# A change to a kernel

A Trainium2 kernel in raw Bass. Each change is traced through the code before it is run; then its result is given, and at the end why.

## The inputs

From the reference program:

~~~python
D_MODEL = 1024
BATCH = 1
SEQ = 128
DEPTH = 1
DEC_BATCH = 1
DEC_SEQ = 512
PAST_LEN = 128
GRID_W = 64
N_HEADS = 8
QK_DIM = 64
V_DIM = 2 * QK_DIM
QK_COLS = N_HEADS * 2 * QK_DIM
V_COLS = N_HEADS * V_DIM
AXIS_DIM = QK_DIM // 2
ROPE_BASE = 10000.0
CONV_W = D_MODEL
CONV_K = 3
N_GROUPS = 4
EXPERTS_PER_GROUP = 4
N_EXPERTS = N_GROUPS * EXPERTS_PER_GROUP
TOP_K = 2
D_EXPERT = 512
Q_BLOCK = 128
IN_COLS = 3 * CONV_W + 2 * QK_COLS + V_COLS + 2 * D_MODEL
EPS = 1e-6
kernel_name = "hybrid_diffusion_conv_diffattn_hmoe_step"
_drawn_inputs = setup_inputs
def setup_inputs(seed: int = 0) -> dict:
    key = jax.random.key(seed)
    ks = jax.random.split(key, 32)
    f32 = jnp.float32
    def nrm(k, shape, scale=1.0):
        return jax.random.normal(k, shape, f32) * scale
    d = D_MODEL
    return {
        "x_prompt": nrm(ks[0], (BATCH, SEQ, d)),
        "x_sample": nrm(ks[1], (DEC_BATCH, DEC_SEQ, d)),
        "cache_k": nrm(ks[2], (DEC_BATCH, DEPTH, PAST_LEN, N_HEADS, 2, QK_DIM)),
        "cache_v": nrm(ks[3], (DEC_BATCH, DEPTH, PAST_LEN, N_HEADS, V_DIM)),
        "c": nrm(ks[4], (DEC_BATCH, d)),
        "c_ctx": nrm(ks[5], (d,)),
        "w_ada": nrm(ks[6], (DEPTH, d, 6 * d), d ** -0.5),
        "b_ada": nrm(ks[7], (DEPTH, 6 * d), 0.02),
        "norm1_g": 1.0 + nrm(ks[8], (DEPTH, d), 0.02),
        "w_in": nrm(ks[9], (DEPTH, d, IN_COLS), d ** -0.5),
        "conv_w": nrm(ks[10], (DEPTH, CONV_K, CONV_W), CONV_K ** -0.5),
        "w_conv_out": nrm(ks[11], (DEPTH, CONV_W, d), CONV_W ** -0.5),
        "q_norm_g": 1.0 + nrm(ks[12], (DEPTH, QK_DIM), 0.02),
        "k_norm_g": 1.0 + nrm(ks[13], (DEPTH, QK_DIM), 0.02),
        "lambda_q1": nrm(ks[14], (DEPTH, QK_DIM), 0.1),
        "lambda_k1": nrm(ks[15], (DEPTH, QK_DIM), 0.1),
        "lambda_q2": nrm(ks[16], (DEPTH, QK_DIM), 0.1),
        "lambda_k2": nrm(ks[17], (DEPTH, QK_DIM), 0.1),
        "subln_g": 1.0 + nrm(ks[18], (DEPTH, V_DIM), 0.02),
        "w_attn_out": nrm(ks[19], (DEPTH, V_COLS, d), V_COLS ** -0.5),
        "w_o": nrm(ks[20], (DEPTH, d, d), d ** -0.5),
        "norm2_g": 1.0 + nrm(ks[21], (DEPTH, d), 0.02),
        "w_grp": nrm(ks[22], (DEPTH, d, N_GROUPS), d ** -0.5),
        "b_grp": nrm(ks[23], (DEPTH, N_GROUPS), 0.01),
        "w_exp": nrm(ks[24], (DEPTH, d, N_EXPERTS), d ** -0.5),
        "b_exp": nrm(ks[25], (DEPTH, N_EXPERTS), 0.01),
        "w1": nrm(ks[26], (DEPTH, N_EXPERTS, d, D_EXPERT), d ** -0.5),
        "w3": nrm(ks[27], (DEPTH, N_EXPERTS, d, D_EXPERT), d ** -0.5),
        "w2": nrm(ks[28], (DEPTH, N_EXPERTS, D_EXPERT, d), D_EXPERT ** -0.5),
    }
def setup_inputs(seed=0):
    import zlib
    import numpy as np
    out = dict(_drawn_inputs(seed))
    spreads = {}
    factors = {'q_norm_g': 6.288,
     'k_norm_g': 2.826,
     'lambda_q1': 8.0,
     'lambda_q2': 4.457,
     'lambda_k2': 3.253,
     'subln_g': 13.319,
     'b_grp': 15.51,
     'b_exp': 14.283,
     'cache_k': 8.0,
     'cache_v': 8.0,
     'norm2_g': 3.943}
    for name, (base, spread) in spreads.items():
        noise = np.random.default_rng([zlib.crc32(name.encode()), seed]).standard_normal(out[name].shape)
        drawn = base * np.exp(spread * noise) if base else spread * noise
        out[name] = __import__('jax').numpy.asarray(drawn.astype(out[name].dtype))
    for name, factor in factors.items():
        out[name] = (out[name] * factor).astype(out[name].dtype)
    return out
~~~

## The kernel

This version passes the check below. Parts that the changes do not touch are left out, as marked.

~~~python
import math
from contextlib import ExitStack
import numpy as np
import concourse.bass as bass
from concourse import mybir
P = 128
D = 1024
N_LAT = 512
N_CTX = 128
T = N_LAT + N_CTX
NT = T // P
CTX = NT - 1
KT = D // P
# ... lines 14 to 20 left out
EXPERTS = 16
# ... lines 22 to 26 left out
CHUNKS = T // SLOTS
# ... lines 28 to 32 left out
LANE = 64
LAST_PAIR = 5
ADA_PAIRS = [(0, 2), (1, 3), (4, 5), (6, 7), (8, 9), (10, 11)]
# ... lines 36 to 79 left out
def psum_jobs():
    def xT(k):
        return ("xT", k, "dve" if k % 2 == 0 else "act")
    jobs = [("ada", 0, "act"), xT(1), ("adaT", 0, "dve"), xT(0), xT(3), ("ada", 1, "act"), xT(2), ("adaT", 1, "dve")]
    jobs += [xT(k) for k in (5, 4, 7, 6)]
    for g in range(GROUPS):
        for z in range(2 * NT):
            paired = g == 0 and z == NT
            if paired:
                jobs.append(("ada", 2, "act"))
            jobs.append(("qk", 2 * NT * g + z, "dve"))
            if z:
                jobs.append(("qkT", 2 * NT * g + z - 1, "act"))
            if paired:
                jobs.append(("adaT", 2, "dve"))
        jobs += [("ada", 3 + g, "act"), ("qkT", 2 * NT * g + 2 * NT - 1, "act"), ("adaT", 3 + g, "dve"), ("kcT", g, "act")]
# ... lines 96 to 108 stand in the diff
EMPTIED = []
_count = {"dve": 0, "act": 0}
for _, _, _who in JOBS:
    _count[_who] += 1
    EMPTIED.append((_who, _count[_who]))
CHUNK_LIST = weight_chunks()
CHUNK = {name: n for n, name in enumerate(CHUNK_LIST)}
# ... lines 116 to 126 left out
def build(nc, io):
    f32, i32, u32 = mybir.dt.float32, mybir.dt.int32, mybir.dt.uint32
    ALU, ACT, AX = mybir.AluOpType, mybir.ActivationFunctionType, mybir.AxisListType.X
    mult, add, sub = ALU.mult, ALU.add, ALU.subtract
    with ExitStack() as ctx:
        def sb(name, cols, dt=f32, rows=P):
            return ctx.enter_context(nc.sbuf_tensor(name, [rows, cols], dt))
        def sem(name):
            return ctx.enter_context(nc.semaphore(name))
        ring = sb("weight_ring", W_SLOTS * CH)
        x_sb = sb("x", NT * D)
        cols = sb("cols", COLS)
        rows = sb("rows", ROWS)
        mod = sb("mod", 96)
        rwts = sb("router_weights", KT * 20)
        ident = sb("ident", P)
# ... lines 143 to 147 left out
        stat = sb("stat", 5 * NT)
# ... lines 149 to 159 left out
        idx_lat = sb("slot_rows_lat", EXPERTS * CHUNKS, u32)
        ramp80 = ramp[:, 0:EXPERTS * CHUNKS]
        idx_ctx = sb("slot_rows_ctx", EXPERTS * CHUNKS, u32)
# ... lines 163 to 175 left out
        Z = 10240
        def at(off, n, rows_=P):
            return arena[0:rows_, off:off + n]
# ... lines 179 to 195 left out
        late_psum, late_T_psum, late_rows_psum = psum_at(1536), psum_at(3072), psum_at(3072)
# ... lines 197 to 201 left out
        to = at(Z + 5120, KT * T).rearrange("p (s k t) -> p s k t", s=4, k=4)
# ... lines 203 to 208 left out
        mod2 = at(0, 4096).rearrange("p (s v n) -> p s v n", s=2, v=2)
        h2 = at(Z + 5120, NT * D).rearrange("p (i n) -> p i n", i=NT)
        x2T = at(Z, KT * T).rearrange("p (i k t) -> p i k t", i=NT, k=KT)
        rw_fold = at(4096, 2 * KT * 20).rearrange("p (v k n) -> p v k n", v=2, k=KT)
        r_part, r_bias = at(4416, 40), at(4456, 40)
        rt = [at(Z + 14336 + 200 * i, 200) for i in range(NT)]
        desc16 = at(Z + 15336, 16)
# ... lines 216 to 222 stand in the diff
        lanes_c = hots[:, 0:KT * LANE].rearrange("p (k l) -> p k l", l=LANE)
        hot_homes = [hots[:, 512:768], ropeS[:, 0:256], ropeS[:, 256:512], ropeC[:, 256:512], at(Z + 3584, 2 * SLOTS)]
# ... lines 225 to 227 left out
        xgT = at(4096, 1024).rearrange("p (k s) -> p k s", k=KT)
# ... lines 229 to 239 left out
        late_slot = [slot[1].rearrange("p (k n) -> p k n", k=KT), slot[3].rearrange("p (k n) -> p k n", k=KT)]
# ... lines 241 to 244 left out
        def col(name):
            return cols[:, COL[name][0]:COL[name][0] + COL[name][1]]
        def row(name):
            return rows[:, ROW[name][0]:ROW[name][0] + ROW[name][1]]
        rows_dram, h2_dram = io["rows_scratch"], io["h2_scratch"]
# ... lines 250 to 262 left out
        s_job = sem("psum_job_done")
# ... lines 264 to 268 left out
        s_late, s_late_rows, s_lateT = sem("late_ada_done"), sem("late_rows_copied"), sem("late_rows_transposed")
        s_late_mod, s_late_packT, s_late_out = sem("late_rowpack_ready"), sem("late_rowpack_transposed"), sem("late_rows_stored")
        s_late_copied, s_late_read = sem("late_rowpackT_copied"), sem("late_sums_read")
# ... lines 272 to 284 left out
        s_g1rows, s_m2rows, s_g2rows = sem("gate1_rows"), sem("mod2_rows"), sem("gate2_rows")
# ... lines 286 to 290 left out
        s_rowsTp, s_rbias, s_rbias_read = sem("rows_transposed"), sem("router_bias_summed"), sem("router_bias_read")
        s_mixT, s_xback, s_ow, s_latew = sem("merged"), sem("x_reloaded"), [sem(f"o_loaded{n}") for n in range(2)], sem("late_ada_loaded")
# ... lines 293 to 298 stand in the diff
        s_xg = [sem(f"tokens_gathered{b}") for b in range(XG)]
        s_T, s_xgT, s_gu, s_sg, s_hh, s_HT, s_hhT, s_d = (sem(n) for n in (
            "xg_transposed", "xgT_copied", "gate_up_done", "silu_done", "hidden_ready", "hidden_transposed", "hiddenT_copied", "down_done"))
        s_gate, s_prod = sem("slot_gates_ready"), sem("y_gated")
        s_ylat, s_y = sem("lat_rows_added"), sem("ctx_rows_added")
        s_whot, s_wtable, s_wslot = sem("weight_rows_ready"), sem("weights_summed"), sem("slot_weights_ready")
        s_rows_of = sem("slot_rows_ready")
        s_acc, s_put = sem("rows_gathered"), [sem(f"rows_put_back{b}") for b in range(2)]
        s_wgu = [sem(f"gate_up_loaded{b}") for b in range(2)]
        s_wd = [sem(f"down_loaded{b}") for b in range(2)]
        s_ofx, s_ofw, s_ofy, s_ofst = sem("more_tokens_gathered"), sem("more_weights_loaded"), sem("more_rows_put"), sem("more_rows_confirmed")
        s_outx = sem("x2_stored")
        block = ctx.enter_context(nc.Block())
        def emptied(eng, j):
            who, count = EMPTIED[j]
            eng.wait_ge(s_emptied[who], count)
        def job_done(eng, kind, n):
            eng.wait_ge(s_job, INDEX[(kind, n)] + 1)
        def job_psum(kind, n):
            return pair[INDEX[(kind, n)] % PAIRS]
# ... lines 319 to 334 left out
        def _(sp):
            sp.dma_start(cols[:, :], io["cols"]).then_inc(s_cols, 16)
            def load_chunk(n):
                if n >= W_SLOTS and CHUNK_LIST[n - W_SLOTS] == ("in", 10):
                    sp.wait_ge(s_vp, NT)
                elif n >= W_SLOTS:
                    sp.wait_ge(s_job, last_use(CHUNK_LIST[n - W_SLOTS]) + 1)
                sp.dma_start(slot[n % W_SLOTS].rearrange("p (k n) -> p k n", k=KT), chunk_src(CHUNK_LIST[n])).then_inc(s_w[n % W_SLOTS], 16)
            sp.dma_start(x_sb[:, 0:4 * D].rearrange("p (i n) -> p i n", i=4), io["x_sample"].rearrange("(i p) n -> p i n", p=P)).then_inc(s_x, 16)
            sp.dma_start(x_sb[:, 4 * D:], io["x_prompt"]).then_inc(s_x, 16)
            for p in range(2):
                for half in range(2):
                    for c in range(2):
# ... lines 348 to 350 left out
                        sp.dma_start(part, src).then_inc(s_w[n] if half else s_early[p], 16)
            sp.dma_start(rows[:, :], io["rows"].to_broadcast([P, ROWS])).then_inc(s_rows, 16)
# ... lines 353 to 358 left out
            def load_feature(j):
# ... lines 360 to 362 left out
                if j < 2:
                    sp.wait_ge(s_job, last_use((("in", 9), ("ada", ADA_PAIRS[4][0]))[j]) + 1)
# ... lines 365 to 374 left out
            for s in range(2):
                for v in range(2):
                    mod_row(mod2[:, s, v, :], 2 * (s + 1) + v).then_inc(s_m2rows, 16)
            sp.dma_start(x_sb[:, 0:4 * D].rearrange("p (i n) -> p i n", i=4), io["x_sample"].rearrange("(i p) n -> p i n", p=P)).then_inc(s_xback, 16)
            sp.dma_start(x_sb[:, 4 * D:], io["x_prompt"]).then_inc(s_xback, 16)
# ... lines 380 to 386 left out
            for lane, n in enumerate(ADA_PAIRS[LAST_PAIR]):
                sp.dma_start(late_slot[lane], chunk_src(("ada", n))).then_inc(s_latew, 16)
            def load_gate_up(e, b):
                for j, w in enumerate((io["w1"], io["w3"])):
                    sp.dma_start(gu_slot[2 * b + j].rearrange("p (k n) -> p k n", k=KT), up_src(w, e)).then_inc(s_wgu[b], 16)
            def load_down(e, b):
                sp.dma_start(down[b].rearrange("p (k n) -> p k n", k=4), down_src(e)).then_inc(s_wd[b], 16)
            for i in range(NT - 1):
                sp.wait_ge(s_x2, 2 * i + 2)
                sp.dma_start(io["y_sample"][P * i:P * (i + 1), :], x_sb[:, D * i:D * (i + 1)]).then_inc(s_outx, 16)
                sp.wait_ge(s_h2, i + 1)
# ... lines 398 to 403 stand in the diff
            load_gate_up(ORDER[1], 1)
            load_down(ORDER[0], 0)
            emptied(sp, INDEX[("wo", 2 * NT - 1)])
            load_down(ORDER[1], 1)
            sp.wait_ge(s_h2out, 16 * NT)
# ... lines 409 to 415 left out
            def more(e, c, k):
                sp.wait_ge(s_d, k * 2 + 2 * EXPERTS)
                for j, w in enumerate((io["w1"], io["w3"])):
                    sp.dma_start(gu_slot[j].rearrange("p (k n) -> p k n", k=KT), up_src(w, e)).then_inc(s_ofw, 16)
# ... lines 420 to 423 left out
            for b in range(2):
                sp.wait_ge(s_put[b], 16 * EXPERTS)
            with sp.If(job > 0):
                sp.wait_ge(s_ofst, job)
                sp.sem_inc(s_ofst, 1)
# ... lines 429 to 431 left out
        def _(pool):
            steps = [0]
            def link(ins):
                steps[0] += 1
                ins.then_inc(s_pool, 1)
                pool.wait_ge(s_pool, steps[0])
# ... lines 438 to 445 left out
            for z in range(2 * NT * GROUPS):
# ... lines 447 to 462 left out
                if i == CTX:
                    g_row = row("qg" if which == 0 else "kg")
                    nc.gpsimd.tensor_tensor(qk_r[b].rearrange("p (s d) -> p s d", d=QK), qk_n[b].rearrange("p (s d) -> p s d", d=QK),
                                            g_row.unsqueeze(1).to_broadcast([P, 8, QK]), mult).then_inc(s_zr, 1)
# ... lines 467 to 476 left out
                nc.gpsimd.tensor_tensor(qk_r[b], qk_r[b], qk_s[b], add).then_inc(s_zr, 1)
            for j in range(len(FEATURES)):
# ... lines 479 to 488 left out
                nc.gpsimd.tensor_tensor(made[:, 0], w21, w22, add).then_inc(s_fs, 1)
# ... lines 490 to 494 left out
            def gather(b, index, signal):
                nc.gpsimd.indirect_dma_start(xg[b], None, h2_dram, bass.IndirectOffsetOnAxis(ap=index, axis=0)).then_inc(signal, 16)
            def take_rows(b, lat, ctx_, signal):
                nc.gpsimd.indirect_dma_start(acc_lat[b], None, io["y_sample"], bass.IndirectOffsetOnAxis(ap=lat, axis=0),
                                             bounds_check=N_LAT - 1, oob_is_err=False).then_inc(signal, 16)
                nc.gpsimd.indirect_dma_start(acc_ctx[b], None, io["y_prompt"], bass.IndirectOffsetOnAxis(ap=ctx_, axis=0),
                                             bounds_check=N_CTX - 1, oob_is_err=False).then_inc(signal, 16)
            def put_lat(b, lat, signal):
                nc.gpsimd.indirect_dma_start(io["y_sample"], bass.IndirectOffsetOnAxis(ap=lat, axis=0), acc_lat[b], None,
                                             bounds_check=N_LAT - 1, oob_is_err=False).then_inc(signal, 16)
# ... lines 505 to 510 stand in the diff
                return slice(ORDER[k] * CHUNKS, ORDER[k] * CHUNKS + 1)
            for k in range(XG):
# ... lines 513 to 530 stand in the diff
                for b in range(2):
                    pool.wait_ge(s_put[b], 16 * EXPERTS)
                now = bass.ds(e * CHUNKS + c, 1)
                nc.gpsimd.tensor_copy(idxc[:, 0:1], idx[:, now])
                nc.gpsimd.tensor_copy(w_now, w_slot[:, now])
                nc.gpsimd.tensor_copy(idxc[:, 2:3], idx_lat[:, now])
                nc.gpsimd.tensor_copy(idxc[:, 3:4], idx_ctx[:, now])
# ... lines 538 to 542 left out
                pool.wait_ge(s_y, k + EXPERTS + 1)
# ... lines 544 to 547 left out
                pool.sem_inc(s_ofst, 1)
            more_chunks(pool, more)
        @block.scalar
        def _(act):
            A = nc.scalar.activation
            def evict(kind, n, out, in_, func=ACT.Copy):
                job_done(act, kind, n)
                return A(out, in_, func).then_inc(s_emptied["act"], 1)
# ... lines 556 to 559 left out
            def xT_copy(k):
                act.wait_ge(s_mod1, k // 4 + 1)
                job_done(act, "xT", k)
                for v, (lo, hi) in enumerate(((0, N_LAT), (N_LAT, T))):
                    last = A(hT[:, k, lo:hi], job_psum("xT", k)[:, lo:hi], ACT.Identity, bias=mod[:, 2 * k + v:2 * k + v + 1],
                             scale=a1[:, 2 * k + v:2 * k + v + 1])
                last.then_inc(s_emptied["act"], 1)
            act.wait_ge(s_cols, 16)
            A(silu_c[:, :], col("cT"), ACT.Silu).then_inc(s_silu, 1)
            act.wait_ge(s_silu, 1)
            act.wait_ge(s_lanes, 1)
            A(lanes_c[:, :, 0:2], silu_c[:, :].rearrange("p (k v) -> p k v", v=2), ACT.Copy).then_inc(s_siluc, 1)
            act.wait_ge(s_x, 32)
            for i in range(ACT_TILES):
                A(xn[:, i, :], x_sb[:, D * i:D * (i + 1)], ACT.Square, accum_out=stat[:, i:i + 1]).then_inc(s_xss, 1)
            act.wait_ge(s_xss, NT)
            act.wait_ge(s_const, 4)
            A(stat[:, NT:2 * NT], stat[:, 0:NT], ACT.Sqrt, bias=eps[:, :], scale=1.0 / D).then_inc(s_xsd, 1)
            act.wait_ge(s_xrs, 1)
            for i in range(ACT_TILES):
                A(xn[:, i, :], x_sb[:, D * i:D * (i + 1)], ACT.Copy, scale=stat[:, 2 * NT + i:2 * NT + i + 1]).then_inc(s_xn, 1)
# ... lines 581 to 587 left out
            A(neglam[:, 2:4], neglam[:, 0:2], ACT.Exp).then_inc(s_lame, 1)
            def qk_stats(z):
# ... lines 590 to 593 left out
                A(qk_s[b], job_psum("qk", z)[:, 0:512], ACT.Square).then_inc(s_sq, 1)
                act.wait_ge(s_ss, z + 1)
                A(qkstat[:, 16 * b + 8:16 * b + 16], qkstat[:, 16 * b:16 * b + 8], ACT.Sqrt, bias=eps[:, :], scale=1.0 / QK).then_inc(s_sd, 1)
# ... lines 597 to 606 left out
            for g in range(GROUPS):
# ... lines 608 to 616 left out
                def v_copy(i):
# ... lines 618 to 620 left out
                    A(v_sb[:, i if i < CTX else 5, :], v_psum(i), ACT.Copy).then_inc(s_vcopied, 1)
                def probs_T(n):
# ... lines 623 to 625 left out
                    A(aT[n % 2][:, 0:N_LAT], psum[:, 3072:3072 + N_LAT], ACT.Copy).then_inc(s_aT, 1)
                def last_probs_T(n):
                    act.wait_ge(s_lastTp, long_items(n + 1))
                    A(aT[n % 2][:, N_LAT:KEYS], psum[:, 3072:3072 + N_CTX], ACT.Copy).then_inc(s_lastT, 1)
# ... lines 630 to 668 left out
            A(rowpackT[:, :], psum[0:48, 3072:3200], ACT.Copy).then_inc(s_rowsT, 1)
            act.wait_ge(s_nv, 16 * GROUPS)
            def oT_copies(q, steps):
                for step in steps:
                    j = oT_step(q, step)
                    if j is not None:
                        i, half = divmod(j, 2)
                        act.wait_ge(s_oTp, j + 1)
                        A(oT[:, 4 * half:4 * half + 4, P * i:P * (i + 1)], psum_at(3072 + 512 * (j % 2)).rearrange("p (h t) -> p h t", h=4),
                          ACT.Copy, scale=rowpack[:, 0:1]).then_inc(s_oT, 1)
            def feature_job(q):
# ... lines 680 to 684 left out
                A(p1, product_psum(q, "p1"), ACT.Copy).then_inc(s_fc, 1)
# ... lines 686 to 692 left out
            for q in range(FJOBS):
                feature_job(q)
                if q == 2:
                    act.wait_ge(s_oss, 1)
                    A(ostat[:, 40:80], ostat[:, 0:40], ACT.Sqrt, bias=eps[:, :], scale=1.0 / P).then_inc(s_osd, 1)
            for j in range(2 * NT):
                i, half = divmod(j, 2)
                act.wait_ge(s_x2, j + 1)
                A(h2[:, i, 512 * half:512 * (half + 1)], x_sb[:, D * i + 512 * half:D * i + 512 * (half + 1)], ACT.Square,
                  accum_out=stat[:, j:j + 1]).then_inc(s_x2ss, 1)
                evict("x2T", j, x2T[:, i, 4 * half:4 * half + 4, :], job_psum("x2T", j)[:, 0:512].rearrange("p (k t) -> p k t", k=4))
                if half:
# ... lines 705 to 713 stand in the diff
            def tokens_T(k):
                act.wait_ge(s_T, k + 1)
                A(xgT.rearrange("p k s -> p (k s)"), psum[:, 0:1024], ACT.Copy).then_inc(s_xgT, 1)
            def gate(k):
                act.wait_ge(s_gu, k + 1)
                A(sg, psum[:, 1024:1536], ACT.Silu).then_inc(s_sg, 1)
            def hidden_T(k):
                act.wait_ge(s_HT, k + 1)
                A(hhT.rearrange("p k s -> p (k s)"), psum[:, 2048:2560], ACT.Copy).then_inc(s_hhT, 1)
            act.wait_ge(s_late, 1)
            A(late_rows, late_psum, ACT.Copy).then_inc(s_late_rows, 1)
            tokens_T(0)
            act.wait_ge(s_late_packT, 1)
            A(late_rowsT, late_rows_psum[0:16, 0:P], ACT.Copy).then_inc(s_late_copied, 1)
# ... lines 728 to 730 left out
            for v in range(2):
                act.dma_start(gate2[:, v, :], rows_dram[48 + 8 * v:56 + 8 * v, :].rearrange("a b -> (a b)").unsqueeze(0)
                              .to_broadcast([P, D])).then_inc(s_g2rows, 16)
# ... lines 734 to 748 left out
        def _(dve):
            V = nc.vector
            steps = [0]
            def link(ins):
                steps[0] += 1
                ins.then_inc(s_dve, 1)
                dve.wait_ge(s_dve, steps[0])
# ... lines 756 to 758 left out
            for i in range(ACT_TILES, NT):
                x_i = x_sb[:, D * i:D * (i + 1)]
                link(V.tensor_tensor(xn[:, i, :], x_i, x_i, mult))
                V.reduce_sum(stat[:, i:i + 1], xn[:, i, :], axis=AX).then_inc(s_xss, 1)
            dve.wait_ge(s_xsd, 1)
            V.reciprocal(stat[:, 2 * NT:3 * NT], stat[:, NT:2 * NT]).then_inc(s_xrs, 1)
            dve.wait_ge(s_xrs, 1)
            for i in range(ACT_TILES, NT):
                V.tensor_scalar(xn[:, i, :], x_sb[:, D * i:D * (i + 1)], stat[:, 2 * NT + i:2 * NT + i + 1], None, mult).then_inc(s_xn, 1)
# ... lines 768 to 815 left out
            def qk_norm(z):
# ... lines 817 to 834 left out
                dve.sem_inc(s_zn, 1)
            m6 = mod[:, :].rearrange("p (s k v) -> p s v k", s=6, v=2)
            rp = rowpack[:, :].rearrange("p (s v k) -> p s v k", s=4, v=2)
# ... lines 838 to 843 left out
            for g in range(GROUPS):
# ... lines 845 to 855 left out
                if g == 1:
# ... lines 857 to 860 left out
                    V.tensor_copy(rp[:, 2], m6[:, 3]).then_inc(s_rowpack, 1)
                def o_copy(n):
                    dve.wait_ge(s_pv, n + 1)
                    if item(n) is None:
                        ov = o_tok[:, CTX, GW * g:GW * (g + 1)].rearrange("p (h n) -> p h n", h=GROUP_HEADS)
                        made = psum[:, 3584:4096].rearrange("p (h n) -> p h n", h=GROUP_HEADS)
                        V.tensor_tensor(ov, made, smc[:, 16:20].unsqueeze(2).to_broadcast([P, GROUP_HEADS, P]), mult).then_inc(s_o, 1)
# ... lines 868 to 871 left out
                def mix(n):
                    dve.wait_ge(s_exp, n + 1)
                    if item(n) is None:
# ... lines 875 to 881 left out
                        V.tensor_tensor(amix[n % 2][:, 0:GW], amix[n % 2][:, 0:GW], prob[n % 2][:, 0, 0:GW], add).then_inc(s_mix, 1)
# ... lines 883 to 888 left out
                    V.scalar_tensor_tensor(out=amix[n % 2], in0=prob[n % 2][:, 1, :], scalar=st[:, 2:3],
                                           in1=prob[n % 2][:, 0, :], op0=mult, op1=add).then_inc(s_mix, 1)
# ... lines 891 to 941 left out
            def feature_job(q, between):
# ... lines 943 to 974 left out
                else:
                    dve.sem_inc(s_fuse, 1)
# ... lines 977 to 988 left out
                else:
                    dve.sem_inc(s_used, 1)
                dve.wait_ge(s_used, q + 1)
                if kind == "at":
                    V.tensor_tensor(mixT[:, n1, 0:HALF], mixT[:, n1, 0:HALF], merged[:, n1, 0:HALF], add).then_inc(s_mixT, 1)
# ... lines 994 to 1019 left out
            V.tensor_tensor(r_bias.rearrange("p (v n) -> p v n", v=2), psum[:, 3072:3112].rearrange("p (v n) -> p v n", v=2),
                            row("b_route").unsqueeze(1).to_broadcast([P, 2, 20]), add).then_inc(s_rbias_read, 1)
# ... lines 1022 to 1027 left out
            def residual(j):
# ... lines 1029 to 1036 left out
                V.tensor_tensor(xs, xs, t_wo, add).then_inc(s_x2, 1)
            def rstd(i):
                return stat[:, 4 * NT + i:4 * NT + i + 1]
            def x2_rstd(i):
                dve.wait_ge(s_x2ss, 2 * i + 2)
                V.tensor_tensor(stat[:, 2 * NT + i:2 * NT + i + 1], stat[:, 2 * i:2 * i + 1], stat[:, 2 * i + 1:2 * i + 2],
                                add).then_inc(s_x2sum, 1)
                dve.wait_ge(s_x2sd, i + 1)
                link(V.reciprocal(rstd(i), stat[:, 3 * NT + i:3 * NT + i + 1]))
            def h2_scaled(i):
                dve.wait_ge(s_m2rows, 64)
                link(V.scalar_tensor_tensor(out=h2[:, i, :], in0=x_sb[:, D * i:D * (i + 1)], scalar=rstd(i),
                                            in1=mod2[:, 0, int(i == CTX), :], op0=mult, op1=mult))
            def h2_shifted(i):
                V.tensor_tensor(h2[:, i, :], h2[:, i, :], mod2[:, 1, int(i == CTX), :], add).then_inc(s_h2, 1)
# ... lines 1052 to 1061 left out
            def choose(i):
# ... lines 1063 to 1068 left out
                V.scalar_tensor_tensor(out=logit, in0=job_psum("route", i)[:, 0:20], scalar=rstd(i), in1=r_bias[:, 20 * v:20 * (v + 1)],
                                       op0=mult, op1=add).then_inc(s_emptied["dve"], 1)
# ... lines 1071 to 1084 left out
                V.tensor_tensor(tile_both(i), tile_masks(i)[:, 0, :], tile_masks(i)[:, 1, :], add).then_inc(s_mask, 1)
# ... lines 1086 to 1099 left out
                V.tensor_tensor(work, tile_masks(i), job_psum("rank", i)[:, 0:16].unsqueeze(1).to_broadcast([P, 2, 16]),
                                mult).then_inc(s_emptied["dve"], 1)
# ... lines 1102 to 1115 left out
            for j in range(1, 2 * NT):
                residual(j - 1)
                if j % 2 == 0:
                    x2_rstd(j // 2 - 1)
                    h2_scaled(j // 2 - 1)
                    h2_shifted(j // 2 - 1)
                    if j >= 4:
                        places(j // 2 - 2)
                elif j >= 3:
                    choose((j - 3) // 2)
# ... lines 1126 to 1134 stand in the diff
            dve.wait_ge(s_pairs, 1)
            V.tensor_scalar(idx[:, :], idxp[:, :], PAIR_ROWS - 1, None, ALU.bitwise_and).then_inc(s_slot, 1)
            job_done(dve, "count", 0)
            V.tensor_copy(counts, job_psum("count", 0)[:, 0:16]).then_inc(s_emptied["dve"], 1)
            link(V.tensor_scalar(idx_lat[:, :], idxp[:, :], PAIRS_ALL + PAIR_ROWS - 1, None, ALU.bitwise_and))
            V.tensor_scalar(idx_ctx[:, :], idx_lat[:, :], N_LAT, None, ALU.bitwise_xor)
            dve.wait_ge(s_slot, 1)
            V.tensor_scalar(is_ctx[:, :], idx[:, :], float(N_LAT), None, ALU.is_ge).then_inc(s_rows_of, 1)
            dve.wait_ge(s_rexp, 1)
            gsum, whole = sums[:, 0:NT], sums[:, NT:2 * NT]
            link(V.reduce_sum(gsum, g_exp.rearrange("p (i n) -> p i n", i=NT), axis=AX))
# ... lines 1146 to 1159 stand in the diff
                for j in range(2):
                    last = V.tensor_scalar(pair_hot[i % 2][:, j, :], ramp80, tile_places(i)[:, j:j + 1],
# ... lines 1162 to 1165 left out
            emptied(dve, INDEX[("count", 0)])
# ... lines 1167 to 1173 left out
            for d in (1, 2, 4, 8):
                link(V.tensor_tensor(b_[:, 16:32], a[:, 16:32], a[:, 16 - d:32 - d], add))
                a, b_ = b_, a
# ... lines 1177 to 1182 stand in the diff
                link(V.tensor_tensor(gate2[:, 1, :], gate2[:, 1, :], gate2[:, 0, :], sub))
            dve.wait_ge(s_wslot, 1)
# ... lines 1185 to 1188 left out
            def slot_gates(flag):
                V.scalar_tensor_tensor(out=gated, in0=gate2[:, 1, :], scalar=flag, in1=gate2[:, 0, :], op0=mult,
                                       op1=add).then_inc(s_gate, 1)
            def add_rows(k, b, landed=None):
                dve.wait_ge(s_gate, k + 1)
                for half in range(2):
                    dve.wait_ge(s_d, k * 2 + (half + 1))
                    part = gated[:, 512 * half:512 * (half + 1)]
                    V.tensor_tensor(part, psum[:, 2560 + 512 * half:3072 + 512 * half], part, mult).then_inc(s_prod, 1)
                    dve.wait_ge(s_prod, k * 2 + (half + 1))
                    if landed is not None:
                        dve.wait_ge(s_acc, landed)
                    rows_ = acc_lat[b][:, 512 * half:512 * (half + 1)]
                    last = V.tensor_tensor(rows_, rows_, part, add)
                last.then_inc(s_ylat, 1)
                V.tensor_tensor(acc_ctx[b], acc_ctx[b], gated, add).then_inc(s_y, 1)
            for e in range(EXPERTS):
                chosen = slice(ORDER[e] * CHUNKS, ORDER[e] * CHUNKS + 1)
                hidden(e, w_slot[:, chosen])
                if e == 1:
                    gate_difference()
                    slot_gates(is_ctx[:, ORDER[0] * CHUNKS:ORDER[0] * CHUNKS + 1])
                if e:
                    add_rows(e - 1, (e - 1) % 2, 32 * e)
                    dve.wait_ge(s_y, e)
                    slot_gates(is_ctx[:, chosen])
            add_rows(EXPERTS - 1, (EXPERTS - 1) % 2, 32 * EXPERTS)
            def more(e, c, k):
                hidden(k + EXPERTS, w_now)
                dve.wait_ge(s_y, k + EXPERTS)
                slot_gates(ctx_now[:, 0:1])
                add_rows(k + EXPERTS, 0)
            more_chunks(dve, more)
        @block.tensor
        def _(pe):
            mm, tr = nc.tensor.matmul, nc.tensor.transpose
            def open_job(kind, n):
                j = INDEX[(kind, n)]
                if j >= PAIRS:
                    emptied(pe, j - PAIRS)
                return pair[j % PAIRS]
            def chunk(name):
                n = CHUNK[name]
                pe.wait_ge(s_w[n % W_SLOTS], 16 * (n // W_SLOTS + 1))
# ... lines 1233 to 1248 stand in the diff
                for t in range(4):
                    last = tr(ps[:, P * t:P * (t + 1)], ada_rows[p % 2][:, P * t:P * (t + 1)], ident[:, :])
                last.then_inc(s_job, 1)
            def early_ada(p):
# ... lines 1253 to 1262 stand in the diff
                for i in range(NT):
                    last = tr(ps[:, P * i:P * (i + 1)], xn[:, i, P * k:P * (k + 1)], ident[:, :])
                last.then_inc(s_job, 1)
# ... lines 1266 to 1275 left out
            def tok_job(kind, n, w, i):
                ps = open_job(kind, n)
# ... lines 1278 to 1281 left out
                last.then_inc(s_job, 1)
            def qk_T(z):
                ps = open_job("qkT", z)
# ... lines 1285 to 1287 left out
                last.then_inc(s_job, 1)
            for g in range(GROUPS):
# ... lines 1290 to 1303 left out
                ps = open_job("kcT", g)
# ... lines 1305 to 1307 left out
                last.then_inc(s_job, 1)
                for n in range(4):
                    emptied(pe, INDEX[("kcT", g)] - n)
                def scores(n):
# ... lines 1312 to 1314 left out
                    if item(n) is None:
                        for h in range(GROUP_HEADS):
                            for c in range(2):
                                half = slice(64 * c, 64 * (c + 1))
# ... lines 1319 to 1349 left out
                for m in range(ITEMS):
# ... lines 1351 to 1358 left out
                    if item(n) is not None:
                        tr(psum[:, 3072:3200], amix[n % 2][:, P * 4:P * 5], ident[:, :]).then_inc(s_lastTp, 1)
# ... lines 1361 to 1377 left out
            tr(psum[0:48, 3072:3200], rowpack[:, 0:48], ident[:, :]).then_inc(s_rowsTp, 1)
# ... lines 1379 to 1389 left out
            def feature_job(q):
# ... lines 1391 to 1410 left out
                def between(step):
                    n = oT_step(q, step)
                    if n is not None:
                        i, half = divmod(n, 2)
# ... lines 1415 to 1430 left out
            for q in range(FJOBS):
                feature_job(q)
                if q == 2 * FCHUNK[("at", 0)] + 1:
                    pe.wait_ge(s_rpart, 1)
                    mm(psum[:, 3072:3112], ones[:, :], r_part, start=True, stop=True).then_inc(s_rbias, 1)
            last_job = FJOBS - 1
            pe.wait_ge(s_fev, 6 * last_job + 4)
            def wo_part(j, ps, part):
# ... lines 1439 to 1442 left out
                for k in range(4 * part, 4 * part + 4):
                    last = mm(ps[:, 0:512], mixT[:, k, P * i:P * (i + 1)], w[:, k, :], start=(k == 0), stop=(k == KT - 1))
                return last
            def x2_T(j):
                i, half = divmod(j, 2)
                ps = open_job("x2T", j)
                pe.wait_ge(s_x2, j + 1)
                for t in range(4):
# ... lines 1451 to 1467 stand in the diff
                last = mm(ps[:, 0:16], tri[:, :], rt[i][:, 32:48], start=True, stop=(i == 0))
                if i:
                    last = mm(ps[:, 0:16], ones[:, :], rt[i - 1][:, 48:64], start=False, stop=True)
                last.then_inc(s_job, 1)
            def table(i):
                pe.wait_ge(s_hot, i + 1)
                for j in range(2):
                    last = mm(table_psum, slot_hot[i][:, j, :], pair_hot[i % 2][:, j, :], start=(i == 0 and j == 0),
                              stop=(i == NT - 1 and j == 1))
                last.then_inc(s_table, 1)
            for j in range(2 * NT):
                ps = open_job("wo", j)
                wo_part(j, ps, 0)
                if j == 2:
# ... lines 1482 to 1507 stand in the diff
                for t in range(KT):
                    every = xg[b].rearrange("p (q k) -> p k q", k=KT)
                    last = tr(psum[:, P * t:P * (t + 1)], every[:, t, :], ident[:, :])
                last.then_inc(s_T, 1)
            def weight_table():
                for i in range(NT):
                    pe.wait_ge(s_whot, i + 1)
                    for j in range(2):
                        last = mm(weight_psum, slot_hot[i][:, j, :], pair_hot[i % 2][:, j, :], start=(i == 0 and j == 0),
                                  stop=(i == NT - 1 and j == 1))
                    last.then_inc(s_wtable, 1)
            def gate_up(k, loaded, value, b, first=False):
                pe.wait_ge(s_xgT, k + 1)
                pe.wait_ge(loaded, value)
                for j in range(2):
# ... lines 1523 to 1529 stand in the diff
                last.then_inc(s_gu, 1)
            def hidden_T(k):
                pe.wait_ge(s_hh, k + 1)
                for t in range(4):
                    every = hh.rearrange("p (q k) -> p k q", k=4)
                    last = tr(psum[:, 2048 + P * t:2048 + P * (t + 1)], every[:, t, :], ident[:, :])
                last.then_inc(s_HT, 1)
            def down_proj(k, loaded, value, b, first=False):
# ... lines 1538 to 1542 left out
                w = down[b].rearrange("p (k n) -> p k n", k=4)
                for half in range(2):
                    for t in range(4):
# ... lines 1546 to 1551 stand in the diff
                last = tr(late_T_psum[:, P * t:P * (t + 1)], late_rows[:, P * t:P * (t + 1)], ident[:, :])
            last.then_inc(s_lateT, 1)
            gate_up(0, s_wgu[0], 32, 0, first=True)
# ... lines 1555 to 1590 left out
def kernel(**inputs):
# ... lines 1592 to 1612 left out
    io = {name: nc.dram_tensor("in_" + name, a.shape, f32, kind="ExternalInput").ap() for name, a in arrays.items()}
    outs = {"y_prompt": (N_CTX, D), "y_sample": (N_LAT, D), "new_k": (P, D), "new_v": (P, D)}
    for name, shape in outs.items():
        io[name] = nc.dram_tensor(name, shape, f32, kind="ExternalOutput").ap()
    for name, shape, dt in (("rows_scratch", (64, P), f32), ("h2_scratch", (T, D), f32), ("y_scratch", (PAIRS_ALL, D), f32),
                            ("table_scratch", (SLOTS, EXPERTS * CHUNKS), u32)):
        io[name] = nc.dram_tensor(name, shape, dt, kind="Internal").ap()
# ... lines 1620 to 1623 left out
~~~

## The check

Each version is built for the chip and then run in the instruction-level simulator with its race detector on. The run must end, and the outputs must be finite and agree with the reference within bounds. A version can fail by a data race, a semaphore race, a deadlock, NaN or inf, wrong values, a read of memory that it has not written, or a refusal by the build. The simulator fills memory that was never written with NaN and refuses most reads of bytes that still belong to an earlier tile.

## Change 1, to the kernel above

~~~diff
--- before.py
+++ after.py
@@ -96,13 +96,13 @@
     for j in range(2 * NT):
         if j:
             jobs.append(("x2T", j - 1, "act"))
-        if j >= 3:
-            jobs.append(("route", (j - 3) // 2, "dve") if j % 2 else ("rank", (j - 4) // 2, "dve"))
+        if j >= 4 and j % 2 == 0:
+            jobs.append(("rank", (j - 4) // 2, "dve"))
         jobs.append(("wo", j, "dve"))
         if j >= 2 and j % 2 == 0:
-            jobs.append(("logitT", (j - 2) // 2, "act"))
+            jobs.append(("route", (j - 2) // 2, "dve"))
     last = NT - 1
-    jobs += [("rank", last - 1, "dve"), ("x2T", 2 * last + 1, "act"), ("logitT", last, "act"), ("route", last, "dve"), ("rank", last, "dve")]
+    jobs += [("rank", last - 1, "dve"), ("x2T", 2 * last + 1, "act"), ("route", last, "dve"), ("rank", last, "dve")]
     return jobs + [("count", 0, "dve")]
 JOBS = psum_jobs()
 INDEX = {(kind, n): j for j, (kind, n, _) in enumerate(JOBS)}
@@ -216,7 +216,6 @@
         g_less, g_exp = at(Z + 15352, 4 * NT), at(Z + 15372, 4 * NT)
         e_less, e_exp = at(Z + 15392, NT), at(Z + 15397, NT)
         sums = at(Z + 15402, 2 * NT)
-        logitT = [at(Z + 15424 + P * b, P, 20) for b in range(2)]
         counts, over, scan, scan2 = at(Z + 15680, 16), at(Z + 15696, 16), at(Z + 15712, 32), at(Z + 15744, 32)
         down = [at(5120, CH), at(Z + 10240, CH)]
         hots = sb("slot_one_hots", (NT - 2) * 2 * SLOTS)
@@ -293,6 +292,7 @@
         s_x2 = sem("x2_ready")
         s_x2ss, s_x2sum, s_x2sd, s_h2, s_h2out = sem("x2_squares"), sem("x2_sums"), sem("x2_sqrt"), sem("h2_ready"), sem("h2_stored")
         s_rpart = sem("router_bias_parts")
+        s_last_rstd, s_last_scaled, s_last_wide = sem("last_tile_rstd"), sem("last_tile_scaled"), sem("last_tile_times_scale")
         s_rexp_in, s_rexp, s_mask, s_hot = sem("route_exp_in"), sem("route_exp"), sem("masks_ready"), sem("one_hots_ready")
         s_ramp, s_table, s_pairs, s_meta = sem("ramp_made"), sem("table_summed"), sem("slot_pairs_ready"), sem("meta_ready")
         s_slot = sem("slot_tokens_ready")
@@ -398,6 +398,8 @@
                 sp.dma_start(h2_dram[P * i:P * (i + 1), :], h2[:, i, :]).then_inc(s_h2out, 16)
             job_done(sp, "wo", 2 * NT - 1)
             load_gate_up(ORDER[0], 0)
+            sp.wait_ge(s_h2, NT)
+            sp.dma_start(h2_dram[P * CTX:P * NT, :], h2[:, CTX, :]).then_inc(s_h2out, 16)
             sp.wait_ge(s_xg[0], 16)
             sp.dma_start(io["y_prompt"], x_sb[:, D * CTX:D * NT]).then_inc(s_outx, 16)
             sp.wait_ge(s_late, 1)
@@ -505,6 +507,11 @@
             def put_ctx(b, ctx_, signal):
                 nc.gpsimd.indirect_dma_start(io["y_prompt"], bass.IndirectOffsetOnAxis(ap=ctx_, axis=0), acc_ctx[b], None,
                                              bounds_check=N_CTX - 1, oob_is_err=False).then_inc(signal, 16)
+            pool.wait_ge(s_m2rows, 64)
+            pool.wait_ge(s_last_scaled, 1)
+            nc.gpsimd.tensor_tensor(h2[:, CTX, :], h2[:, CTX, :], mod2[:, 0, 1, :], mult).then_inc(s_last_wide, 1)
+            pool.wait_ge(s_last_wide, 1)
+            nc.gpsimd.tensor_tensor(h2[:, CTX, :], h2[:, CTX, :], mod2[:, 1, 1, :], add).then_inc(s_h2, 1)
             pool.wait_ge(s_slot, 1)
             pool.wait_ge(s_h2out, 16 * NT)
             def column(k):
@@ -513,18 +520,21 @@
                 gather(k, idx[:, column(k)], s_xg[k])
             pool.wait_ge(s_rows_of, 1)
             pool.wait_ge(s_outx, 16 * NT)
+            def put_rows(k):
+                pool.wait_ge(s_ylat, k + 1)
+                put_lat(k % 2, idx_lat[:, column(k)], s_put[k % 2])
+                pool.wait_ge(s_y, k + 1)
+                put_ctx(k % 2, idx_ctx[:, column(k)], s_put[k % 2])
             for k in range(EXPERTS):
-                lat, ctx_ = idx_lat[:, column(k)], idx_ctx[:, column(k)]
                 if k >= 2:
                     pool.wait_ge(s_put[k % 2], 32 * (k // 2))
-                take_rows(k % 2, lat, ctx_, s_acc)
+                take_rows(k % 2, idx_lat[:, column(k)], idx_ctx[:, column(k)], s_acc)
                 if k + XG < EXPERTS:
                     pool.wait_ge(s_T, k + 1)
                     gather(k % XG, idx[:, column(k + XG)], s_xg[k % XG])
-                pool.wait_ge(s_ylat, k + 1)
-                put_lat(k % 2, lat, s_put[k % 2])
-                pool.wait_ge(s_y, k + 1)
-                put_ctx(k % 2, ctx_, s_put[k % 2])
+                if k:
+                    put_rows(k - 1)
+            put_rows(EXPERTS - 1)
             copies = steps[0]
             def more(e, c, k):
                 pool.wait_ge(s_T, k + EXPERTS)
@@ -705,9 +715,8 @@
                     act.wait_ge(s_x2sum, i + 1)
                     A(stat[:, 3 * NT + i:3 * NT + i + 1], stat[:, 2 * NT + i:2 * NT + i + 1], ACT.Sqrt, bias=eps[:, :],
                       scale=1.0 / D).then_inc(s_x2sd, 1)
-                    evict("logitT", i, logitT[i % 2], job_psum("logitT", i)[0:20, 0:P])
-            act.wait_ge(s_h2, NT)
-            act.dma_start(h2_dram[P * CTX:P * NT, :], h2[:, CTX, :]).then_inc(s_h2out, 16)
+            act.wait_ge(s_last_rstd, 1)
+            A(h2[:, CTX, :], x_sb[:, D * CTX:D * NT], ACT.Copy, scale=stat[:, 5 * NT - 1:5 * NT]).then_inc(s_last_scaled, 1)
             act.wait_ge(s_rexp_in, 1)
             A(g_exp, g_less, ACT.Exp)
             A(e_exp, e_less, ACT.Exp).then_inc(s_rexp, 1)
@@ -1126,9 +1135,8 @@
             residual(2 * NT - 1)
             places(NT - 2)
             x2_rstd(NT - 1)
-            h2_scaled(NT - 1)
+            dve.sem_inc(s_last_rstd, 1)
             choose(NT - 1)
-            h2_shifted(NT - 1)
             places(NT - 1)
             dve.wait_ge(s_table, NT)
             V.tensor_scalar(idxp[:, :], table_psum, float(PAIRS_ALL), None, add).then_inc(s_pairs, 1)
@@ -1146,14 +1154,6 @@
             link(V.scalar_tensor_tensor(out=whole, in0=e_exp, scalar=1.0, in1=gsum, op0=add, op1=mult))
             link(V.reciprocal(comb[:, 0:NT], whole))
             link(V.tensor_tensor(comb[:, NT:2 * NT], comb[:, 0:NT], e_exp, mult))
-            dve.wait_ge(s_lateT, 1)
-            late = late_T_psum.rearrange("p (t l v) -> p l t v", t=4, v=2)
-            for lane, n in enumerate(ADA_PAIRS[LAST_PAIR]):
-                last = V.tensor_tensor(mod[:, 8 * n:8 * n + 8].rearrange("p (n v) -> p n v", v=2), late[:, LANE // 2 * lane],
-                                       col("b_ada")[:, 4 * n:4 * n + 4].unsqueeze(2).to_broadcast([P, 4, 2]), add)
-            last.then_inc(s_late_read, 1)
-            dve.wait_ge(s_late_read, 1)
-            V.tensor_copy(rp[:, 3], m6[:, 5]).then_inc(s_late_mod, 1)
             for i in range(NT):
                 if i >= 2:
                     dve.wait_ge(s_wtable, i - 1)
@@ -1177,6 +1177,14 @@
             link(V.tensor_copy(meta[:, 0:16], counts))
             link(V.tensor_copy(meta[:, 16:32], a[:, 15:31]))
             V.tensor_copy(meta[:, 32:33], a[:, 31:32]).then_inc(s_meta, 1)
+            dve.wait_ge(s_lateT, 1)
+            late = late_T_psum.rearrange("p (t l v) -> p l t v", t=4, v=2)
+            for lane, n in enumerate(ADA_PAIRS[LAST_PAIR]):
+                last = V.tensor_tensor(mod[:, 8 * n:8 * n + 8].rearrange("p (n v) -> p n v", v=2), late[:, LANE // 2 * lane],
+                                       col("b_ada")[:, 4 * n:4 * n + 4].unsqueeze(2).to_broadcast([P, 4, 2]), add)
+            last.then_inc(s_late_read, 1)
+            dve.wait_ge(s_late_read, 1)
+            V.tensor_copy(rp[:, 3], m6[:, 5]).then_inc(s_late_mod, 1)
             dve.wait_ge(s_rows_of, 1)
             def gate_difference():
                 dve.wait_ge(s_g2rows, 32)
@@ -1233,16 +1241,16 @@
                 return slot[n % W_SLOTS].rearrange("p (k n) -> p k n", k=KT)
             pe.wait_ge(s_const, 4)
             pe.wait_ge(s_siluc, 1)
-            def ada_part(p, ps, half, srcs):
-                for k in range(4 * half, 4 * half + 4):
+            def ada_part(p, ps, steps, srcs):
+                for k in steps:
                     for lane, w in enumerate(srcs):
                         last = mm(ps[LANE * lane:LANE * (lane + 1), 0:512], lanes_c[:, k, :], w[:, k, :], start=(k == 0), stop=(k == KT - 1))
                 return last
             def ada(p):
                 ps = open_job("ada", p)
                 srcs = [chunk(("ada", n)) for n in ADA_PAIRS[p]]
-                ada_part(p, ps, 0, srcs)
-                ada_part(p, ps, 1, srcs).then_inc(s_job, 1)
+                ada_part(p, ps, range(0, 4), srcs)
+                ada_part(p, ps, range(4, KT), srcs).then_inc(s_job, 1)
             def ada_T(p):
                 ps = open_job("adaT", p)
                 emptied(pe, INDEX[("ada", p)])
@@ -1253,10 +1261,10 @@
                 ps = open_job("ada", p)
                 srcs = [slot[2 * p + c].rearrange("p (k n) -> p k n", k=KT) for c in range(2)]
                 pe.wait_ge(s_early[p], 32)
-                ada_part(p, ps, 0, srcs)
+                ada_part(p, ps, range(0, 4), srcs)
                 for n in ADA_PAIRS[p]:
                     chunk(("ada", n))
-                ada_part(p, ps, 1, srcs).then_inc(s_job, 1)
+                ada_part(p, ps, range(4, KT), srcs).then_inc(s_job, 1)
             def x_T(k):
                 ps = open_job("xT", k)
                 pe.wait_ge(s_xn, NT)
@@ -1451,17 +1459,15 @@
                     lo = D * i + 512 * half + P * t
                     last = tr(ps[:, P * t:P * (t + 1)], x_sb[:, lo:lo + P], ident[:, :])
                 last.then_inc(s_job, 1)
-            def logit_T(i):
-                ps = open_job("logitT", i)
-                for half in range(2):
-                    emptied(pe, INDEX[("x2T", 2 * i + half)])
-                    for k in range(4 * half, 4 * half + 4):
-                        last = mm(ps[0:20, 0:P], rw_fold[:, int(i == CTX), k, :], x2T[:, i, k, :], start=(k == 0), stop=(k == KT - 1))
-                last.then_inc(s_job, 1)
+            def route_part(i, ps, half):
+                emptied(pe, INDEX[("x2T", 2 * i + half)])
+                for k in range(4 * half, 4 * half + 4):
+                    last = mm(ps[:, 0:20], x2T[:, i, k, :], rw_fold[:, int(i == CTX), k, :], start=(k == 0), stop=(k == KT - 1))
+                return last
             def route(i):
                 ps = open_job("route", i)
-                emptied(pe, INDEX[("logitT", i)])
-                tr(ps[:, 0:20], logitT[i % 2], ident[0:20, 0:20]).then_inc(s_job, 1)
+                route_part(i, ps, 0)
+                route_part(i, ps, 1).then_inc(s_job, 1)
             def rank(i):
                 ps = open_job("rank", i)
                 pe.wait_ge(s_mask, i + 1)
@@ -1482,26 +1488,28 @@
                     pe.wait_ge(s_rbias_read, 1)
                 if j:
                     x2_T(j - 1)
-                if j >= 3:
-                    route((j - 3) // 2) if j % 2 else rank((j - 4) // 2)
+                if j >= 4 and j % 2 == 0:
+                    rank((j - 4) // 2)
                 if j >= 5 and j % 2:
                     table((j - 5) // 2)
                 wo_part(j, ps, 1).then_inc(s_job, 1)
                 if j >= 2 and j % 2 == 0:
-                    logit_T((j - 2) // 2)
+                    route((j - 2) // 2)
             rank(NT - 2)
+            ps = open_job("route", NT - 1)
+            route_part(NT - 1, ps, 0)
             x2_T(2 * NT - 1)
-            logit_T(NT - 1)
-            route(NT - 1)
+            route_part(NT - 1, ps, 1).then_inc(s_job, 1)
             pe.wait_ge(s_latew, 32)
-            ada_part(LAST_PAIR, late_psum, 0, late_slot)
+            ada_part(LAST_PAIR, late_psum, range(0, 4), late_slot)
             table(NT - 2)
             rank(NT - 1)
+            ada_part(LAST_PAIR, late_psum, range(4, 6), late_slot)
             table(NT - 1)
             ps = open_job("count", 0)
             pe.wait_ge(s_rexp_in, 1)
             mm(ps[:, 0:16], ones[:, :], rt[NT - 1][:, 48:64], start=True, stop=True).then_inc(s_job, 1)
-            ada_part(LAST_PAIR, late_psum, 1, late_slot).then_inc(s_late, 1)
+            ada_part(LAST_PAIR, late_psum, range(6, 8), late_slot).then_inc(s_late, 1)
             emptied(pe, INDEX[("count", 0)])
             def tokens_T(k, gathered, value, b):
                 pe.wait_ge(gathered, value)
@@ -1523,7 +1531,6 @@
                     if first and j == 1:
                         pe.wait_ge(s_late_mod, 1)
                         tr(late_rows_psum[0:16, 0:P], rowpack[:, 48:64], ident[:, :]).then_inc(s_late_packT, 1)
-                        weight_table()
                     w = gu_slot[2 * b + j].rearrange("p (k n) -> p k n", k=KT)
                     for t in range(KT):
                         last = mm(psum[:, 1024 + 512 * j:1536 + 512 * j], xgT[:, t, :], w[:, t, :], start=(t == 0), stop=(t == KT - 1))
@@ -1546,6 +1553,7 @@
                         last = mm(psum[:, 2560 + 512 * half:3072 + 512 * half], hhT[:, t, :], w[:, t, 512 * half:512 * (half + 1)],
                                   start=(t == 0), stop=(t == 3))
                     last.then_inc(s_d, 1)
+            weight_table()
             tokens_T(0, s_xg[0], 16, 0)
             pe.wait_ge(s_late_rows, 1)
             for t in range(4):
~~~

### Trace

1. The hunks, in order.
 - Job list: `logitT` jobs dropped; `route` follows `wo`, `rank` keeps its place. PSUM pair indices shift.
 - `logitT` SBUF buffers removed; `s_last_rstd`, `s_last_scaled`, `s_last_wide` added.
 - SP: now stores `h2[:, CTX, :]` after waiting `s_h2 >= NT`.
 - Pool: multiplies and adds the last tile, reading `mod2`, and increments `s_h2`.
 - Pool: `put_rows(k - 1)` moves behind `take_rows(k)`; touches `acc_lat`, `acc_ctx`, `s_acc`, `s_put`.
 - ACT: the evict and the DMA go, a scaled Copy of tile 5 comes.
 - DVE: last-tile h2 work replaced by `sem_inc(s_last_rstd, 1)`; the late block moves behind `s_meta`.
 - PE: `ada_part` takes a range; `route` multiplies directly; tail reordered; `weight_table()` moves before `tokens_T(0...)`.

2. Job numbering. Twelve opening jobs, 27 for each of two groups and two paired ones give 68. Then wo0=68, x2T0=69, wo1=70, x2T1=71, wo2=72, route0=73, x2T2=74, wo3=75, x2T3=76, rank0=77, wo4=78, route1=79. At the end wo11=99, rank4=100, x2T11=101, route5=102, rank5=103, count=104. Does DVE evict in list order? DVE runs residual 0, 1, 2, choose 0, residual 3, places 0, residual 4, choose 1, and at the end residual 10, choose 4, residual 11, places 4, choose 5, places 5, count. The list has wo2, route0, wo3, rank0, then wo10, route4, wo11, rank4, route5, rank5, count. The orders agree.

3. Can `open_job` block forever? The number of pairs is on a left-out line; the four-job drain after `kcT` fits four. Then rank0 (77) needs 73, emptied by choose(0), issued at DVE trip 3. wo5 (81) needs rank0, emptied at trip 4 after PE has issued it. wo11 (99) needs rank3 (95), issued at PE trip 10. route5 (102), opened before x2T11, needs 98 = x2T10, issued at trip 11. x2T11 needs route4 (97). `s_job` still rises x2T11, then route5. No cycle appears.

4. The direct route. `mm(ps[:, 0:20], x2T[:, i, k, :], rw_fold[...])` gives 128 token rows by 20 columns, the shape that `choose` reads. Part 0 of route5 is open while x2T11 writes another pair, so under the Trainium skill's PSUM page (bits cleared per bank and quadrant) its group survives. The late split 0-3, 4-5, 6-7 covers all k once, with start at 0 and stop at 7, in bank 3 (1536/512); the final jobs write only the first 512 columns of a pair.

5. Last tile. Is `stat[:, 5 * NT - 1:5 * NT]` the right column? 29 = 4*6+5 = `rstd(5)`, linked before the `sem_inc`. The ACT Copy overwrites the squares, which DVE had waited for through `s_x2ss >= 12`. Pool waits `s_m2rows >= 64`, then `s_last_scaled`, and waits `s_last_wide` between its two operations. Operands are fp32 in SBUF, and indices [0,1] and [1,1] are scale and shift for CTX.

6. Is `down[1]` (Z+10240 onward) loaded over tile 5 of h2 (also Z+10240)? SP waits `s_xg[0] >= 16` first, and Pool issues that gather only after `s_h2out >= 96`, so the store has read the tile. The sixth `s_h2` increment follows DVE's fifth through `s_last_rstd`. Closed.

7. Moved DVE block and weight table. PE `weight_table` needs `s_whot`, now produced before DVE waits `s_lateT`; PE reaches the late transposes afterward. `s_late_mod` precedes the second gate/up half, and DVE's wait on `s_wslot` comes later. No cycle. The home of `weight_psum` is left out, so its overlap with banks 0-1 cannot be judged.

8. Pool expert loop, by hand. Old trip 0: take 0, gather, wait `s_ylat >= 1`, put, wait `s_y >= 1`, put. Old trip 1 then issued take 1. `s_y >= 1` implies that DVE had passed `dve.wait_ge(s_acc, landed)` with 32, so take 0 had landed before take 1 was issued.

9. New trip 0: `take_rows(0, ...)` issues two DMAs, each adding 16 to `s_acc`; then `pool.wait_ge(s_T, 1)` and a gather. `if k:` is false, so no `s_ylat` or `s_y` wait stands. New trip 1: no `s_put` wait as k < 2, and `take_rows(1, ...)` issues two more DMAs on the same `s_acc`. Does anything prove take 0 landed? `s_T` counts PE transposes of `xg`, unrelated to `acc_lat[0]`. Nothing does.

10. DVE: `add_rows(0, 0, 32)` waits `s_acc >= 32`. Up to 64 increments can now be in flight from four DMAs. The Trainium skill's DMA page states that each of 16 engines posts its own +1, that DMAs on one queue are not ordered, and that two in-flight DMAs sharing a semaphore can satisfy a wait before the earlier has landed. Thus some from take 0's lat DMA, some from its ctx DMA and the rest from take 1 can meet 32 with `acc_ctx[0]` or `acc_lat[0]` incomplete.

11. Middle trip k=7: `pool.wait_ge(s_put[1], 96)` covers put 5 only. Take 7 is issued before `put_rows(6)` waits for `s_ylat >= 7`, while DVE may still wait `s_acc >= 224` for take 6. Last trip k=15 is alike: takes 14 and 15 share the count around 480; only the final wait at 512 needs every increment.

12. Data side: take k also overlaps put k-1 in DRAM. The former code did not wait for that put's completion either, and whether neighbours in `ORDER` share tokens is on a left-out line. Buffer reuse itself is held by `s_put[k % 2]`.

13. Weighing: job order, last-tile handoff and late block hold on the printed lines. The shared `s_acc` with two takes in flight has no ordering from trip 1 on, and its threshold can be met by different increments. The expected first failure is a semaphore race at DVE's wait for 32. A plain data race on `acc_ctx` or `acc_lat` is its consequence and ranks second.

Verdict before the run: it fails with a semaphore race (chance of passing: 12 in 100).

### Result

The version failed with a semaphore race.

~~~text
SemaphoreRace: DVE (I-3836) waits for semaphore $232 rows_gathered >= 32, which can be met by Pool (I-618) (incremented it to 16), Pool (I-621) (incremented it to 32) and also by Pool (I-628) (incremented it to 48), Pool (I-631) (incremented it to 64): on hardware the wait may pass after either.
~~~

## Trying a fix

Steps 9 and 10 found it: DVE's `rows_gathered >= 32` counts take 0 (I-618, I-621), while take 1 (I-628, I-631) may fill it. Each buffer needs its own semaphore; `s_put[k % 2]` already separates takes of one buffer. Restoring the old `put_rows` place would undo the change.

~~~diff
--- before.py
+++ after.py
@@ -304,5 +304,5 @@
         s_whot, s_wtable, s_wslot = sem("weight_rows_ready"), sem("weights_summed"), sem("slot_weights_ready")
         s_rows_of = sem("slot_rows_ready")
-        s_acc, s_put = sem("rows_gathered"), [sem(f"rows_put_back{b}") for b in range(2)]
+        s_acc, s_put = [sem(f"rows_gathered{b}") for b in range(2)], [sem(f"rows_put_back{b}") for b in range(2)]
         s_wgu = [sem(f"gate_up_loaded{b}") for b in range(2)]
         s_wd = [sem(f"down_loaded{b}") for b in range(2)]
@@ -529,5 +529,5 @@
                 if k >= 2:
                     pool.wait_ge(s_put[k % 2], 32 * (k // 2))
-                take_rows(k % 2, idx_lat[:, column(k)], idx_ctx[:, column(k)], s_acc)
+                take_rows(k % 2, idx_lat[:, column(k)], idx_ctx[:, column(k)], s_acc[k % 2])
                 if k + XG < EXPERTS:
                     pool.wait_ge(s_T, k + 1)
@@ -1206,5 +1206,5 @@
                     dve.wait_ge(s_prod, k * 2 + (half + 1))
                     if landed is not None:
-                        dve.wait_ge(s_acc, landed)
+                        dve.wait_ge(s_acc[b], landed)
                     rows_ = acc_lat[b][:, 512 * half:512 * (half + 1)]
                     last = V.tensor_tensor(rows_, rows_, part, add)
@@ -1218,8 +1218,8 @@
                     slot_gates(is_ctx[:, ORDER[0] * CHUNKS:ORDER[0] * CHUNKS + 1])
                 if e:
-                    add_rows(e - 1, (e - 1) % 2, 32 * e)
+                    add_rows(e - 1, (e - 1) % 2, 32 * ((e + 1) // 2))
                     dve.wait_ge(s_y, e)
                     slot_gates(is_ctx[:, chosen])
-            add_rows(EXPERTS - 1, (EXPERTS - 1) % 2, 32 * EXPERTS)
+            add_rows(EXPERTS - 1, (EXPERTS - 1) % 2, 16 * EXPERTS)
             def more(e, c, k):
                 hidden(k + EXPERTS, w_now)
~~~

Take k + 2 waits for put k, which follows `s_ylat` and so DVE's wait for take k; no later increment can fill it. Expert k waits for 32 * (k // 2 + 1), ending at 256. One semaphore is added. What remains is a left-out use of `s_acc`, or DRAM rows shared between take k and put k - 1; the latter pair was unordered in the passing kernel too. A pass is likely. Chance of passing: 85 in 100.

The patched version passed the check.

The run confirms that two counts, one per buffer, clear the race with takes still issued before `put_rows(k - 1)`; a chip did not run the patched version. The patch cures the fault: it adds no wait and gives up only one more semaphore, keeping the overlap. The changed thresholds were tested together, none alone. The left-out use of `s_acc` that the forecast feared did not show; DRAM rows shared between neighbouring experts remain open.

## Why change 1 failed

The rule is that two DMAs in flight must not share a semaphore with a pending threshold below their joint total, unless the later increments are ordered after that wait or after the increments that it counts; the Trainium skill's DMA page gives the mechanism, since each engine posts its +1 on its own. Before the change, Pool's waits on `s_ylat` and `s_y` stood between one take and the next, and both counts rise only after DVE's wait on the earlier take. On a chip, DVE could add to stale `acc_lat[0]` or `acc_ctx[0]`, so the output could be wrong.

The trace in hindsight. The verdict before the run was right. Steps 8 to 10 decided it and hold. The 96, 224, 480 and 512 of step 11 recount correctly.

Steps 1 to 6 take the kernel for six tiles, and that is false. `T` is 512 + 128 = 640, so `NT` is 5 and the last tile, `CTX`, is tile 4. In step 2 a group has 23 jobs, not 27, so with its two groups wo0 is 60, not 68. The list ends wo9=85, rank3=86, x2T9=87, route4=88, rank4=89, count=90, and DVE still evicts in list order. In steps 3 and 4 the last jobs are likewise wo9, x2T9 and route4: wo9 needs rank2 (81), route4 needs x2T8 (84), and x2T9 needs route3 (83), so the argument against a cycle is unchanged. In step 5 the column is 24 = 4*5+4 = `rstd(4)`, and the wait is `s_x2ss >= 10`. In step 6 the last tile of `h2` begins at Z+9216 and ends where `down[1]` begins, at Z+10240, so the two do not overlap. The gather waits for `s_h2out >= 80`, and Pool's increment of `s_h2` is the fifth.

Step 3 takes four pairs from the drain after `kcT`, and `PAIRS` is on a left-out line. Steps 7 and 12 leave open the place of `weight_psum` and whether neighbours in `ORDER` share tokens. The patched version keeps both arrangements and the simulator accepted them, but the printed lines show neither. The job order, last-tile handoff and late block also stand unchanged in it.

To carry over. When a software-pipelining change issues the next DMA before the wait that consumed the previous one, check whether both now increment one semaphore that a pending wait tests below their joint total. If they do, give each in-flight buffer its own count, with thresholds recomputed for it, or order the later increments after that wait or after the increments that it counts.
